# A change to a kernel

A Trainium2 kernel in raw Bass. Each change is traced through the code before it is run; then its result is given, and at the end why.

## The inputs

From the reference program:

~~~python
D_MODEL = 1024
BATCH = 1
SEQ = 256
DEPTH = 2
HEAD_DIM = 64
N_HEADS = D_MODEL // HEAD_DIM
SB_HEADS = N_HEADS // 2
NSA_HEADS = N_HEADS - SB_HEADS
NSA_KV_GROUPS = 2
FOX_HEADS = N_HEADS
CMP_LEN = 32
CMP_STRIDE = 16
SEL_LEN = 64
SEL_TOP = 16
WINDOW = 512
N_BRANCH = 3
Q_BLOCK = 128
ROPE_THETA = 500000.0
ROT_DIM = HEAD_DIM // 4
D_FF = 256 * ((8 * D_MODEL // 3 + 255) // 256)
CONV_WIDTH = 3
NORM_EPS = 1e-6
N_EVEN = (DEPTH + 1) // 2
N_ODD = DEPTH // 2
SB_W = SB_HEADS * HEAD_DIM
NSA_QW = NSA_HEADS * HEAD_DIM
NSA_KVW = NSA_KV_GROUPS * HEAD_DIM
EVEN_SPLITS = (SB_W, SB_W, SB_W, NSA_QW) + (NSA_KVW,) * 6 + (NSA_HEADS * N_BRANCH,)
EVEN_IN = sum(EVEN_SPLITS)
FOX_W = FOX_HEADS * HEAD_DIM
ODD_SPLITS = (FOX_W, FOX_W, FOX_W, FOX_HEADS)
ODD_IN = sum(ODD_SPLITS)
N_A_LAYERS = DEPTH // 2
N_B_LAYERS = DEPTH - N_A_LAYERS
D_FF_2 = 2816
A_HEADS = 8
A_KEY_DIM = 128
A_VAL_DIM = D_MODEL // A_HEADS
A_FORGET_DIM = A_HEADS * A_KEY_DIM
A_CHUNK = 64
B_GROUPS = 3
def setup_inputs(seed=0):
    out = dict(first_inputs(seed))
    for name, value in second_inputs(seed + 1).items():
        if name != "x":
            out[name + "_2"] = value
    return out
def setup_inputs(seed=0):
    import zlib
    import numpy as np
    out = dict(_drawn_inputs(seed))
    spreads = {}
    factors = {'ev_cmp_pos_k': 8.0, 'ffn_conv_b': 3.286, 'k_gain_2': 4.075, 'b_q_gain_2': 3.897}
    for name, (base, spread) in spreads.items():
        noise = np.random.default_rng([zlib.crc32(name.encode()), seed]).standard_normal(out[name].shape)
        drawn = base * np.exp(spread * noise) if base else spread * noise
        out[name] = jnp.asarray(drawn.astype(out[name].dtype))
    for name, factor in factors.items():
        out[name] = (out[name] * factor).astype(out[name].dtype)
    return out
~~~

## The kernel

This version passes the check below. Parts that the changes do not touch are left out, as marked.

~~~python
import math
from contextlib import ExitStack
import numpy as np
import concourse.bass as bass
from concourse import mybir
P = 128
T = 256
D = 1024
KT = D // P
DFF = 2816
CW = 256
NJ = DFF // CW
# ... lines 13 to 15 left out
DH = 64
# ... lines 17 to 30 left out
def constants():
    c = {}
    idx = np.arange(P)
# ... lines 34 to 58 left out
    c["sb_negkeep"] = np.where(keep, -1.0, 0.0).astype(np.float32)
    c["sb_bias"] = np.where(keep, 0.0, NEG).astype(np.float32)
    c["suffix"] = (idx[:, None] >= idx[None, :]).astype(np.float32)
    tpos = (np.arange(2)[None, :, None] * P + idx[:, None, None])
    ok = (np.arange(N_CMP) * 16 + 31)[None, None, :] <= tpos
    c["cmp_bias"] = np.where(ok, 0.0, NEG).astype(np.float32).reshape(P, 2 * N_CMP)
    c["cmp_keep"] = ok.astype(np.float32).reshape(P, 2 * N_CMP)
    lv = [np.eye(P, dtype=bool)]
    for b in (64, 32, 16, 8, 4, 2, 1):
        s, t = idx[:, None] // b, idx[None, :] // b
        lv.append((s % 2 == 0) & (t == s + 1))
    c["level"] = np.stack(lv, 1).astype(np.float32).reshape(P, 8 * P)
# ... lines 71 to 79 stand in the diff
    msk = np.zeros((16, 3, 384), np.float32)
    for g, (w, dil) in enumerate(((128, 1), (512, 4), (2048, 16))):
        okd = (dist >= 0) & (dist <= w) & (dist % dil == 0)
        dd = np.clip(dist, 0, w).astype(np.int32)
        large = 16 + (np.log(np.maximum(dd, 1) / 16) / math.log(2048 / 16) * 16).astype(np.int32)
        bucket = np.where(dd < 16, dd, np.minimum(large, 31))
        hot[bucket[okd], g, u[okd]] = 1.0
        msk[:, g, :] = np.where(okd, 0.0, NEG)[None, :]
    c["hot"] = hot.reshape(32, 3 * 384)
    c["rel_mask"] = msk.reshape(16, 3 * 384)
    packed = {"ident": c["ident"]}
# ... lines 91 to 104 left out
def build(nc, A, out, plan=PLAN):
    ctx = ExitStack()
    with ctx:
        names = [0]
        def sb(name, shape, dt=F32):
            return ctx.enter_context(nc.sbuf_tensor(name, shape, dt))
        def sem(name):
            return ctx.enter_context(nc.semaphore(name))
        ring = [sb(f"ring{i}", [P, 2048]) for i in range(RING)]
        x = sb("x", [P, KT, T])
        hi = [sb(f"hi{i}", [P, 2048], F32R) for i in range(RING)]
# ... lines 116 to 123 stand in the diff
        convv = sb("convv", [P, 2, CONV_ROWS])
        eps_c, one_c = sb("eps_c", [P, 1]), sb("one_c", [P, 1])
        mean_d = sb("mean_d", [P, P])
        zero16 = sb("zero16", [1, P], BF16)
        ident = sb("ident", [P, P])
        bank = [ctx.enter_context(nc.psum_tensor(f"bank{i}", [P, 512], F32)) for i in range(8)]
        arena = sb("arena", [P, ARENA])
        top = [0]
        def take(*shape, at=None):
            n = int(np.prod(shape))
            o = top[0] if at is None else at
            top[0] = o + n
            assert top[0] <= ARENA, top[0]
            v = arena[:, o:o + n]
            if len(shape) == 2:
                return v.rearrange("p (a b) -> p a b", a=shape[0])
            if len(shape) == 3:
                return v.rearrange("p (a b c) -> p a b c", a=shape[0], b=shape[1])
            return v
# ... lines 143 to 159 left out
        lo_ok = {"V": sem("lo_ok_v"), "P": sem("lo_ok_p")}
        xh_new = sem("xh_new")
        gh_ok = sem("gh_ok")
        chunk_mul = sem("chunk_mul")
# ... lines 164 to 183 left out
        def cols(w, c0, n=CW):
            return ("cols", w, c0, n)
        W = {
            "ev_in": A["ev_w_in"], "ev_out": A["ev_w_out"], "od_in": A["od_w_in"], "od_out": A["od_w_out"],
            "hg_in": A["a_w_in_2"], "hg_out": A["a_w_out_2"], "kv": A["w_kv_2"], "dq": A["b_w_q_2"],
            "do": A["b_w_o_2"],
        }
        ffn_in = {"conv0": A["ffn_w_in"][0], "conv1": A["ffn_w_in"][1]}
        ffn_out = {"conv0": A["ffn_w_out"][0], "conv1": A["ffn_w_out"][1]}
        for i in range(4):
            ffn_in[f"glu{i}"] = A["ffn_w_in_2"][i // 2, i % 2]
            ffn_out[f"glu{i}"] = A["ffn_w_out_2"][i // 2, i % 2]
# ... lines 196 to 202 stand in the diff
            "kv": [cols("kv", CW * c) for c in range(24)],
            "dilated": [cols("dq", CW * c) for c in range(12)] + [cols("do", CW * c) for c in range(4)],
            "final": [],
        }
        info = {}
        n_chunk = n_y = n_x = n_ff = n_st = n_xg = n_sq = 0
        def prep(block, y):
            nonlocal n_x, n_st, n_xg, n_sq
# ... lines 211 to 270 left out
        def split_hi(act, n, it=0):
            act.wait_ge(chunk_in[n % RING], 16 * (n // RING + 1) + 16 * (CHUNKS_TURN // RING) * it)
            if n >= RING:
                act.wait_ge(chunk_mul, n - RING + 1 + CHUNKS_TURN * it)
            nc.scalar.activation(hi[n % RING][:, 0:words[n]], ring[n % RING][:, 0:words[n]], ACT.Copy).then_inc(hi_ok, 1)
        def split_lo(eng, ns, n, it=0):
            eng.wait_ge(hi_ok, n + 1 + CHUNKS_TURN * it)
            w = words[n]
            ns.tensor_tensor(lo[n % RING][:, 0:w], ring[n % RING][:, 0:w], hi[n % RING][:, 0:w].bitcast(F32),
                             ALU.subtract).then_inc(lo_ok[lo_by[n]], 1)
        def hi_until(act, n):
            while done_hi[0] <= min(n, total_chunks - 1):
                split_hi(act, done_hi[0])
                done_hi[0] += 1
        def lo_until(dve, n):
            while done_lo[0] <= min(n, total_chunks - 1):
                if lo_by[done_lo[0]] == "V":
                    split_lo(dve, nc.vector, done_lo[0])
                done_lo[0] += 1
        def alpha(b):
            return 0.5 if b.startswith("glu") else 1.0
        before = {plan[i + 1] if i + 1 < len(plan) else "end": plan[i] for i in range(len(plan))}
        def slot(n, width=CW, of=None):
            return (ring if of is None else of)[n % RING][:, 0:KT * width].rearrange("p (k n) -> p k n", k=KT)
        def product(out_, lh, ll, rh, rl, start, stop, **kw):
            nc.tensor.matmul(out_, lh, rh, start=start, stop=False, **kw)
            nc.tensor.matmul(out_, lh, rl, start=False, stop=False, **kw)
            return nc.tensor.matmul(out_, ll, rh, start=False, stop=stop, **kw)
        class Soft:
            def __init__(self, tag, units, ns, att, pt, nm, rr, copies):
                self.units, self.ns, self.att, self.pt, self.nm, self.rr = units, ns, att, pt, nm, rr
                self.lag = 3 if ns == 1 else 2
                self.nr = len(att)
                self.copies = copies
                self.before = {"pe": {}, "dve": {}, "act": {}}
                self.qk = sem(tag + "_qk")
                self.masked = sem(tag + "_masked")
                self.max = sem(tag + "_max")
                self.exp = sem(tag + "_exp")
                self.rec = sem(tag + "_rec")
                self.p = sem(tag + "_p")
                self.turned = sem(tag + "_turned")
                self.ptok = sem(tag + "_pt")
                self.pv = sem(tag + "_pv")
                self.oh = sem(tag + "_oh")
                self.o = sem(tag + "_o")
        def soft_pe(pe, s):
            U, ns = len(s.units), s.ns
            def pv(w):
                u, g = divmod(w, ns)
                un = s.units[u]
                ob, pb = bank[6 + un["pair"] % 2], un["pb"]
                pe.wait_ge(s.ptok, w + 1)
                if un["first"] and pb == 0 and g == 0 and un["pair"] >= 2:
                    pe.wait_ge(s.o, un["pair"] - 1)
# ... lines 326 to 332 left out
                nc.tensor.matmul(ob[pb:pb + DH, P:T], sub["v"][1], q[:, T:384], start=False,
                                 stop=un["last"] and g == ns - 1, skip_group_check=True).then_inc(s.pv, 1)
            for i in range(U + s.lag):
                if i in s.before["pe"]:
                    s.before["pe"][i](pe)
                if i < U:
                    if s.units[i].get("ready") is not None:
                        pe.wait_ge(*s.units[i]["ready"])
                    for g in range(ns):
# ... lines 342 to 346 left out
                        cum = s.units[i].get("cum")
# ... lines 348 to 356 left out
                if j >= 0:
                    pe.wait_ge(s.p, j + 1)
                    for g in range(ns):
# ... lines 360 to 362 left out
                        B = bank[3 + w % 2]
# ... lines 364 to 366 left out
                        nc.tensor.transpose(B[:, T:384], e[:, P:T], ident[:, :]).then_inc(s.turned, 1)
# ... lines 368 to 370 left out
        def soft_dve(dve, s):
            U, ns = len(s.units), s.ns
            nrec = [0]
            def weights(u):
                un = s.units[u]
                dve.wait_ge(s.exp, u + 1)
                r = s.rr[:, u % 4, 2:4]
                nc.vector.reciprocal(r, s.rr[:, u % 4, 0:2]).then_inc(s.rec, 1)
                nrec[0] += 1
                dve.wait_ge(s.rec, nrec[0])
                if un.get("gate") is not None:
                    nc.vector.tensor_tensor(r, r, un["gate"], ALU.mult).then_inc(s.rec, 1)
                    nrec[0] += 1
                    dve.wait_ge(s.rec, nrec[0])
                e = s.att[u % s.nr]
                nc.vector.tensor_scalar(e[:, :, 0:T], e[:, :, 0:T], s.rr[:, u % 4, 3:4], None, ALU.mult)
                nc.vector.tensor_scalar(e[:, :, T:384], e[:, :, T:384], s.rr[:, u % 4, 2:3], None,
                                        ALU.mult).then_inc(s.p, 1)
            def pair_low(u):
                if u >= 0 and s.units[u]["last"] and s.units[u]["pb"] == DH:
                    pair = s.units[u]["pair"]
                    dve.wait_ge(s.oh, pair + 1)
                    h, l, src = s.copies(pair, bank[6 + pair % 2][:, 0:T])
                    nc.vector.tensor_tensor(l, src, h.bitcast(F32), ALU.subtract).then_inc(s.o, 1)
            for i in range(U + 1):
                if i in s.before["dve"]:
                    s.before["dve"][i](dve)
                if i >= s.lag + 2:
                    pair_low(i - s.lag - 2)
                if i < U:
                    un = s.units[i]
                    if i >= s.nr:
                        dve.wait_ge(s.turned, ns * (i - s.nr + 1))
                    e = s.att[i % s.nr]
                    if un.get("wait") is not None:
                        dve.wait_ge(*un["wait"])
                    for g in range(ns):
# ... lines 408 to 412 left out
                            nc.vector.scalar_tensor_tensor(e[:, g, 0:T], S[:, 0:T], un["cq"][1], add[:, 0:T],
                                                           ALU.add, ALU.add)
                            nc.vector.scalar_tensor_tensor(e[:, g, T:384], S[:, T:384], un["cq"][0], add[:, T:384],
                                                           ALU.add, ALU.add).then_inc(s.masked, 1)
                        else:
                            nc.vector.tensor_tensor(e[:, g, :], S[:, 0:384], add, ALU.add).then_inc(s.masked, 1)
                    dve.wait_ge(s.masked, (i + 1) * ns)
                    nm = s.nm[:, i % 4, :]
                    nc.vector.tensor_reduce(nm[:, 1:2], e[:, :, 0:T], AXXY, ALU.max, negate=True)
                    nc.vector.tensor_reduce(nm[:, 0:1], e[:, :, T:384], AXXY, ALU.max, negate=True).then_inc(s.max, 1)
                if i >= 1:
                    weights(i - 1)
            for u in range(U - 1 - s.lag, U):
                pair_low(u)
        def soft_act(act, s):
            U, ns = len(s.units), s.ns
            def pair_out(u):
                un = s.units[u]
                if un["last"] and un["pb"] == DH:
                    act.wait_ge(s.pv, ns * (u + 1))
                    h, _, src = s.copies(un["pair"], bank[6 + un["pair"] % 2][:, 0:T])
                    nc.scalar.activation(h, src, ACT.Copy).then_inc(s.oh, 1)
            for i in range(U + s.lag):
                if i in s.before["act"]:
                    s.before["act"][i](act)
                u = i - 1
                if 0 <= u < U:
                    act.wait_ge(s.max, u + 1)
                    e = s.att[u % s.nr]
                    nc.scalar.activation(e[:, :, 0:T], e[:, :, 0:T], ACT.Exp, bias=s.nm[:, u % 4, 1:2],
                                         accum_out=s.rr[:, u % 4, 1:2])
                    nc.scalar.activation(e[:, :, T:384], e[:, :, T:384], ACT.Exp, bias=s.nm[:, u % 4, 0:1],
                                         accum_out=s.rr[:, u % 4, 0:1]).then_inc(s.exp, 1)
# ... lines 446 to 448 left out
                if j >= 0:
                    for g in range(ns):
                        w = j * ns + g
                        act.wait_ge(s.turned, w + 1)
                        if w >= 3:
                            act.wait_ge(s.pv, w - 2)
                        nc.scalar.activation(s.pt[w % 3], bank[3 + w % 2][:, 0:384], ACT.Copy).then_inc(s.ptok, 1)
# ... lines 456 to 463 left out
        def pe_chunk(pe, n, B, mode, width=CW, first=None, tiles=None):
            wait_split(pe, n)
            wh, wl = slot(n, width, hi), slot(n, width, lo)
            last = None
            if mode == "fm":
                for e in range(0, width, P):
                    m = min(P, width - e)
                    for k in range(KT):
                        if first is not None and e == 0 and k % 2 == 0:
                            pe.wait_ge(xg_new, first + k // 2 + 1)
                        if tiles is not None and e == 0:
                            tiles(k)
                        last = product(B[0:m, (e // P) * T:(e // P + 1) * T], wh[:, k, e:e + m], wl[:, k, e:e + m],
                                       xh[:, k, :], xl[:, k, :], k == 0, k == KT - 1)
            elif mode == "tm":
                for t in range(2):
                    tt = slice(t * P, (t + 1) * P)
                    for k in range(KT):
                        last = product(B[:, t * CW:t * CW + width], xh[:, k, tt], xl[:, k, tt], wh[:, k, :], wl[:, k, :],
                                       k == 0, k == KT - 1)
            last.then_inc(chunk_mul, 1)
        def pe_residual(pe, b, n0, tiles):
            for i in range(4):
                pe_chunk(pe, n0 + i, bank[4 + i], "fm", tiles=tiles if i == 0 else None)
        def first_xg(b):
            return info[b]["prep"]["xg0"]
        def ff_in(pe, j, par, n, F, first, it=None):
            if first is None:
                pe.wait_ge(ff_read, 2 * (F + j))
            for h in range(2):
                wait_split(pe, n + h, it)
                wh, wl = slot(n + h, of=hi), slot(n + h, of=lo)
                B = bank[2 * par + h]
# ... lines 497 to 503 left out
                last.then_inc(chunk_mul, 1)
        def ff_out(pe, j, par, n, F, it=None, tail=False):
# ... lines 506 to 516 left out
            last.then_inc(chunk_mul, 1)
# ... lines 518 to 537 left out
        def dve_ff_step(dve, b, j, par, F, first, conv, it=None):
# ... lines 539 to 545 left out
            rs2 = rs_b[:, :].unsqueeze(1).broadcast_to([P, 2, T])
            dve.wait_ge(chunk_mul, c_of)
            ga = bank[2 * par][:, :].rearrange("p (e t) -> p e t", e=2)
            ub = bank[2 * par + 1][:, :].rearrange("p (e t) -> p e t", e=2)
            dst = ff_a[:, par, :, 2:2 + T] if conv is not None else ff_c[:, par, :, :]
            nc.vector.tensor_tensor(dst, ga, rs2, ALU.mult).then_inc(ff_read, 1)
            nc.vector.tensor_tensor(ff_b[:, par, :, :], ub, rs2, ALU.mult).then_inc(ff_read, 1)
# ... lines 553 to 576 left out
            nc.vector.tensor_tensor(ff_g[:, par, :, :], ff_s[:, par, :, :], ff_b[:, par, :, :],
                                    ALU.mult).then_inc(ff_prod, 1)
            dve.wait_ge(gh_ok, F + j + 1)
            nc.vector.tensor_tensor(gl[:, par, :, :], ff_g[:, par, :, :], gh[:, par, :, :].bitcast(F32),
                                    ALU.subtract).then_inc(ff_act, 1)
# ... lines 582 to 706 left out
        def make_even():
            top[0] = 0
            SQ, SK, NQ = take(4, T), take(4, T), take(4, T)
            KD = take(4, T)
            KRAW, KCR = take(2, T), take(16)
            KCV = take(2, T)
# ... lines 713 to 723 left out
            LK, AZ = take(8, 384), take(8, 384)
            top[0] = m0
            att = [take(1, 384) for _ in range(6)]
            pt = [take(384) for _ in range(3)]
            NM, RR = take(4, 2), take(4, 4)
# ... lines 729 to 734 left out
            pj_fm, pj_tm = sem("ev_fm"), sem("ev_tm")
# ... lines 736 to 757 left out
            units = []
            for h in range(8):
                g, pb = h // 4, (h % 2) * DH
                for br in range(2):
                    un = {"pair": h // 2, "pb": pb, "first": br == 0, "last": br == 1,
# ... lines 763 to 769 left out
            soft = Soft("nsa", units, 1, att, pt, NM, RR,
# ... lines 771 to 775 left out
            def pe_part(pe):
                for c in range(12):
# ... lines 778 to 784 left out
                    B = bank[c % 4]
# ... lines 786 to 823 left out
                def sb_scores(h):
                    pb = (h % 2) * DH
                    k, q, B = SK[pb:pb + DH, h // 2, :], SQ[pb:pb + DH, h // 2, :], bank[h]
# ... lines 827 to 846 left out
                for i, h in enumerate(sb_heads):
                    pe.wait_ge(lk_ok, i + 1)
                    B, L = bank[h], LK[:, h, :]
# ... lines 850 to 855 left out
                for i, h in enumerate(sb_heads):
                    pb = (h % 2) * DH
                    pe.wait_ge(a_ok, i + 1)
                    O, L = bank[h - h % 2][pb:pb + DH, :], LK[:, h, :]
# ... lines 860 to 864 left out
                for h in range(8):
                    pb = (h % 2) * DH
# ... lines 867 to 880 left out
                pe_residual(pe, "even", n0 + 12, lambda k: pe.wait_ge(soft.o, k - 3) if k >= 4 else None)
            def dve_part(dve):
                dve.wait_ge(const_in, 16)
                nc.vector.memset(ONES[:, :], 1.0).then_inc(ones_ok, 1)
                def rs2(n=2):
                    return rs_b[:, :].unsqueeze(1).broadcast_to([P, n, T])
                for c in range(11):
# ... lines 888 to 890 left out
                    dve.wait_ge(chunk_mul, n0 + c + 1)
                    B = bank[c % 4][:, :].rearrange("p (e t) -> p e t", e=2)
                    if c in (0, 1, 6, 7):
                        dst, s = (SQ if c < 2 else NQ)[:, 2 * (c % 2):2 * (c % 2) + 2, :], DH ** -0.5
                    elif c < 4:
                        dst, s = SK[:, 2 * (c - 2):2 * (c - 2) + 2, :], 1.0
                    elif c == 8:
                        dst, s = KCV, 1.0
                    else:
                        nc.vector.tensor_tensor(KRAW[:, c - 9, :], B[:, 0, :], rs_b[:, :], ALU.mult).then_inc(pj_fm, 1)
                        continue
                    nc.vector.scalar_tensor_tensor(dst, B, s, rs2(), ALU.mult, ALU.mult).then_inc(pj_fm, 1)
# ... lines 903 to 907 left out
                dve.wait_ge(pj_fm, 7)
# ... lines 909 to 918 left out
                for i, (src, buf, n, g) in enumerate(ropes):
# ... lines 920 to 925 left out
                    nc.vector.tensor_tensor(t, bank[i % 4][:, 0:n], sin, ALU.mult).then_inc(rope, 1)
                    nc.vector.tensor_tensor(buf, src if g is None else bank[i % 4][:, T:T + n], cos,
                                            ALU.mult).then_inc(rope, 1)
                    dve.wait_ge(rope, 3 * i + 2)
                    nc.vector.tensor_tensor(buf, buf, t, ALU.add).then_inc(rope, 1)
                for i, h in enumerate(sb_heads):
# ... lines 932 to 935 left out
                    nc.vector.tensor_tensor(LK[:, h, :], LK[:, h, :], C["sb_negkeep"][:, :], ALU.mult).then_inc(lk_ok, 1)
# ... lines 937 to 946 left out
                for i, p in enumerate(h // 2 for h in sb_heads[::2]):
                    dve.wait_ge(sb_o, i + 1)
                    nc.vector.tensor_tensor(xl[:, p, :], bank[2 * p][:, 0:T], xh[:, p, :].bitcast(F32),
                                            ALU.subtract).then_inc(sb_ol, 1)
# ... lines 951 to 968 left out
                nc.vector.tensor_tensor(cp, cs, CM[:, :].unsqueeze(2).broadcast_to([P, 16, N_CMP]),
                                        ALU.mult).then_inc(c_p, 1)
                soft_dve(dve, soft)
            def act_part(act):
                act.dma_start(consts, A["consts_even"]).then_inc(const_in, 16)
# ... lines 974 to 978 left out
                for i in range(2):
                    act.dma_start(PE_[32 * i:32 * i + 32, :], A["cmp_pos"][:, i * P:(i + 1) * P]).then_inc(cmp_in, 16)
                act.wait_ge(rs_new, info["even"]["st"])
                for c in (4, 5, 9, 10, 11):
                    hi_until(act, n0 + c + 2)
                    act.wait_ge(chunk_mul, n0 + c + 1)
# ... lines 985 to 994 left out
                    last.then_inc(pj_tm, 1)
                hi_until(act, n0 + 14)
                for i, h in enumerate(sb_heads):
                    act.wait_ge(z_mm, i + 1)
                    nc.scalar.activation(AZ[:, h, :], bank[h][:, 0:384], ACT.Abs).then_inc(z_abs, 1)
                    if i % 4 == 3:
                        act.wait_ge(z_abs, i + 1)
                        half = AZ[:, h - 3:h + 1, :]
                        nc.scalar.activation(half, half, ACT.Exp, scale=-1.0).then_inc(z_exp, 1)
# ... lines 1004 to 1010 left out
                for i, p in enumerate(h // 2 for h in sb_heads[::2]):
                    act.wait_ge(sb_pv, 2 * i + 2)
                    nc.scalar.activation(xh[:, p, :], bank[2 * p][:, 0:T], ACT.Copy).then_inc(sb_o, 1)
                act.wait_ge(c_v, 3)
                cs = CS[:, :, 0:N_CMP]
                nc.scalar.activation(cs, cs, ACT.Exp).then_inc(c_e, 1)
                act.wait_ge(c_t, 1)
                for i in range(4):
                    nc.scalar.activation(PTC[0:N_CMP, 2 * i:2 * i + 2, :], bank[i][0:N_CMP, :].rearrange(
                        "p (h t) -> p h t", h=2), ACT.Copy).then_inc(c_pt, 1)
                soft_act(act, soft)
            return {"pe": pe_part, "dve": dve_part, "act": act_part}
# ... lines 1023 to 1029 stand in the diff
            pt = [take(384) for _ in range(3)]
# ... lines 1031 to 1069 stand in the diff
                dve.wait_ge(chunk_mul, n0 + 1)
                dve.wait_ge(small_in, 16 * 3)
# ... lines 1072 to 1102 stand in the diff
                act.wait_ge(f_lin, 1)
                nc.scalar.activation(AB[0:16, :], LF[0:16, :], ACT.Abs).then_inc(f_abs, 1)
                act.wait_ge(f_abs, 1)
                nc.scalar.activation(AB[0:16, :], AB[0:16, :], ACT.Exp, scale=-1.0).then_inc(f_abs, 1)
# ... lines 1107 to 1122 stand in the diff
            LV = [take(8, T) for _ in range(2)]
            V = take(2, D)
            SA, SBt = take(8, T), take(8, P)
            LB, OML = take(8), take(8)
            OSQ, RN, OT = FP, LV[0], LV[1]
            consts, C, const_in = block_consts("hgrn")
            mean_e = take(P)
            mean_ok = sem("hg_mean_ok")
            pj_fm, pj_tm = sem("hg_fm"), sem("hg_tm")
            lb_d, lb_s, lb_o = sem("hg_lb_d"), sem("hg_lb_s"), sem("hg_lb_o")
            sig, gate, lnf, silu, cum = sem("hg_sig"), sem("hg_gate"), sem("hg_ln"), sem("hg_silu"), sem("hg_cum")
# ... lines 1134 to 1146 left out
            def level_pe(pe, l):
# ... lines 1148 to 1153 left out
                for i, (kind, lv, t, hh) in enumerate(by_level[l]):
# ... lines 1155 to 1157 left out
                    B = bank[4 + g % 3]
# ... lines 1159 to 1169 left out
            def pe_part(pe):
                done = 0
                for c in range(16):
                    if c == 2:
                        pe_stats(pe, "hgrn")
                    if c >= 4:
                        pe.wait_ge(pj_fm, min(c - 3, 12))
# ... lines 1177 to 1183 left out
                pe.wait_ge(pj_tm, 4)
# ... lines 1185 to 1198 left out
                pe_residual(pe, "hgrn", n0 + 16, lambda k: pe.wait_ge(o_l, k // 2 + 1))
            def dve_part(dve):
                rs2 = rs_b[:, :].unsqueeze(1).broadcast_to([P, 2, T])
                nc.vector.memset(mean_e[:, :], 1.0 / P).then_inc(mean_ok, 1)
                def evac(c):
                    lo_until(dve, n0 + c + 2)
                    dve.wait_ge(chunk_mul, n0 + c + 1)
                    B = bank[c % 4][:, :].rearrange("p (e t) -> p e t", e=2)
                    dst = (FP, Q, GG)[c // 4][:, 2 * (c % 4):2 * (c % 4) + 2, :]
                    nc.vector.tensor_tensor(dst, B, rs2, ALU.mult).then_inc(pj_fm, 1)
                nc.vector.tensor_tensor(LB[:, :], vecs[:, ROW_LB:ROW_LB + 8], vecs[:, ROW_LB + 8:ROW_LB + 16],
                                        ALU.subtract).then_inc(lb_d, 1)
                dve.wait_ge(lb_s, 1)
                nc.vector.tensor_scalar(OML[:, :], LB[:, :], -1.0, 1.0, ALU.mult, ALU.add).then_inc(lb_o, 1)
# ... lines 1213 to 1215 left out
                for hd in range(8):
# ... lines 1217 to 1219 left out
                    nc.vector.tensor_scalar(KK[:, hd, :], KK[:, hd, :], OML[:, hd:hd + 1], None,
                                            ALU.mult).then_inc(gate, 1)
# ... lines 1222 to 1224 left out
                for hd in range(8):
                    nc.vector.tensor_tensor_scan(FP[:, hd, :], one_c[:, :].broadcast_to([P, T]), SG[:, hd, :], 0.0, ALU.mult,
                                                 ALU.add).then_inc(cum, 1)
                dve.wait_ge(cum, 8)
                evac(8)
                def diff(l):
# ... lines 1231 to 1236 left out
                    nc.vector.tensor_tensor(lv[:, :, 0, :], ref, cv[:, :, 0, :], ALU.subtract).then_inc(d_k, 1)
                def keys(l):
# ... lines 1239 to 1242 left out
                    nc.vector.tensor_tensor(lv[:, :, 0, :], lv[:, :, 0, :], kv[:, :, 0, :], ALU.mult).then_inc(l_k, 1)
                def take_out(l):
                    for i, (kind, lv, t, hh) in enumerate(by_level[l]):
                        g = first_of[l] + i
                        dve.wait_ge(l_mm, g + 1)
                        B = bank[4 + g % 3][:, :].rearrange("p (h t) -> p h t", h=4)
                        hs = slice(4 * hh, 4 * hh + 4)
                        dst = SBt[:, hs, :] if t and kind != "cross" else SA[:, hs, 0:P]
# ... lines 1251 to 1270 left out
                def outputs_low(p):
                    dve.wait_ge(o_h, p + 1)
                    two = slice(2 * p, 2 * p + 2)
                    nc.vector.tensor_tensor(xl[:, two, :], OT[:, two, :], xh[:, two, :].bitcast(F32),
                                            ALU.subtract).then_inc(o_l, 1)
                for p in range(4):
                    dve.wait_ge(o_rn, 5 + p)
                    dst = OT[:, 2 * p:2 * p + 2, :]
                    nc.vector.scalar_tensor_tensor(dst, bank[p][:, :].rearrange("p (e t) -> p e t", e=2),
                                                   vecs[:, ROW_OUT_GAIN:ROW_OUT_GAIN + 1], RN[:, 2 * p:2 * p + 2, :],
                                                   ALU.mult, ALU.mult).then_inc(o_n, 1)
# ... lines 1282 to 1286 left out
            def act_part(act):
# ... lines 1288 to 1327 left out
                for p in range(4):
                    act.wait_ge(o_rn, p + 1)
                    nc.scalar.activation(RN[:, 2 * p:2 * p + 2, :], RN[:, 2 * p:2 * p + 2, :], ACT.Exp,
                                         scale=-0.5).then_inc(o_rn, 1)
# ... lines 1332 to 1334 left out
            def pool_part(pool):
                for l in range(8):
                    b, buf = blocks[l], LV[l % 2]
                    cv = FP[:, :, :].rearrange("p h (n two b) -> p (h n) two b", two=2, b=b)
                    lv = buf[:, :, :].rearrange("p h (n two b) -> p (h n) two b", two=2, b=b)
                    qv = Q[:, :, :].rearrange("p h (n two b) -> p (h n) two b", two=2, b=b)
                    ref = cv[:, :, 1, 0:1].broadcast_to([P, 8 * T // (2 * b), b])
                    pool.wait_ge(cum, 8)
                    if l >= 2:
                        pool.wait_ge(l_mm, first_of[l])
                    nc.gpsimd.tensor_tensor(lv[:, :, 1, :], cv[:, :, 1, :], ref, ALU.subtract).then_inc(d_q, 1)
                    pool.wait_ge(silu, 4)
                    pool.wait_ge(l_e, l + 1)
                    nc.gpsimd.tensor_tensor(lv[:, :, 1, :], lv[:, :, 1, :], qv[:, :, 1, :], ALU.mult).then_inc(l_q, 1)
# ... lines 1349 to 1351 left out
        def make_head_norm(tag, dst, gain, tmp_sq, tmp_r, block_c, reverse=False):
# ... lines 1353 to 1363 left out
            def pe_part(pe):
# ... lines 1365 to 1378 left out
            def dve_part(dve):
                rs2 = rs_b[:, :].unsqueeze(1).broadcast_to([P, 2, T])
                for c in range(12):
                    lo_until(dve, n0 + c + 2)
                    dve.wait_ge(chunk_mul, n0 + c + 1)
                    B = bank[c % 4][:, :].rearrange("p (e t) -> p e t", e=2)
                    d2, r2 = dst[:, 2 * c:2 * c + 2, :], rs2
                    if reverse:
                        d2, B, r2 = turned_round(d2), *(v.rearrange("p e (a b) -> p e a b", a=2) for v in (B, rs2))
# ... lines 1388 to 1400 left out
            def act_part(act):
# ... lines 1402 to 1413 left out
        def make_kv():
# ... lines 1415 to 1420 left out
            small_in, rel_mm, rel_ok, v_ok = sem("kv_small_in"), sem("kv_rel_mm"), sem("kv_rel_ok"), sem("kv_v")
            def pe_part(pe):
# ... lines 1423 to 1441 left out
            def dve_part(dve):
# ... lines 1443 to 1452 left out
            def act_part(act):
                act.dma_start(HOT[0:32, :, :], A["hot"].rearrange("b (g u) -> b g u", g=3)).then_inc(small_in, 16)
                act.dma_start(RM[0:16, :, :], A["rel_mask"].rearrange("b (g u) -> b g u", g=3)).then_inc(small_in, 16)
                act.dma_start(RB[0:32, :], A["rel_bias"]).then_inc(small_in, 16)
# ... lines 1457 to 1460 left out
                for c in range(12, 24):
                    hi_until(act, n0 + c + 2)
                    act.wait_ge(chunk_mul, n0 + c + 1)
# ... lines 1464 to 1472 left out
        def make_dilated():
# ... lines 1474 to 1483 left out
            pt = [take(384) for _ in range(3)]
            att = [take(3, 384), take(3, 384), att2]
            REL = [take(3, 384) for _ in range(2)]
            NM, RR, QG = take(4, 2), take(4, 4), take(3)
            def copies(p, y):
# ... lines 1489 to 1494 left out
            units = []
            for h in range(16):
                pb = (h % 2) * DH
# ... lines 1498 to 1502 left out
            soft = Soft("dil", units, 3, att, pt, NM, RR, copies)
# ... lines 1504 to 1512 left out
            def pe_part(pe):
# ... lines 1514 to 1516 left out
                pe_residual(pe, "dilated", n0 + 12, lambda k: pe.wait_ge(soft.o, k + 1))
            def dve_part(dve):
                nc.vector.tensor_scalar(QG[:, :], vecs[:, ROW_QG:ROW_QG + 3], DH ** -0.5, None, ALU.mult).then_inc(qg_ok, 1)
# ... lines 1520 to 1522 left out
            def act_part(act):
                act_n(act)
                soft_act(act, soft)
            def pool_part(pool):
                pool.wait_ge(rel_sent, 16)
                pool.wait_ge(s["lin"], 1)
                for h in range(16):
                    if h >= 2:
                        pool.wait_ge(soft.masked, 3 * (h - 1))
                    for lo, n, u0 in ((0, T, 0), (T, P, P)):
                        src = bass.AP(tensor=rel_rows.tensor, offset=h * 1152 + u0, ap=[[1, P], [384, 3], [1, n]])
                        pool.dma_start(REL[h % 2][:, :, lo:lo + n], src).then_inc(rel_in[h % 2], 16)
            return {"pe": pe_part, "dve": dve_part, "act": act_part, "pool": pool_part}
        makers = {"even": make_even, "fox": make_fox, "hgrn": make_hgrn, "kv": make_kv, "dilated": make_dilated}
        parts = {b: makers[b]() for b in plan if b in makers}
        block = ctx.enter_context(nc.Block())
        @block.sync
        def _(sp):
            sp.dma_start(ident[:, :], A["ident"]).then_inc(first_in, 16)
            sp.dma_start(vec_in[0:VEC_ROWS, 0, :], A["vec_rows"]).then_inc(first_in, 16)
            for l in range(2):
                sp.dma_start(vec_in[0:CONV_ROWS, 1 + l, :], A["conv_rows"][l]).then_inc(first_in, 16)
            sp.dma_start(x_rows, A["x"].rearrange("(a p) d -> p a d", p=P)).then_inc(x_tok, 16)
# ... lines 1546 to 1580 left out
        def _(act):
# ... lines 1582 to 1590 left out
            for t in range(2):
                for h in range(2):
                    act.wait_ge(vec_t, 4 + 2 * t + h)
                    nc.scalar.activation(sq[:, 4 * t + 2 * h:4 * t + 2 * h + 2, :], bank[2 * t + h][:, :].rearrange(
                        "p (e t) -> p e t", e=2), ACT.Copy).then_inc(sq_new, 1)
# ... lines 1596 to 1599 left out
        def _(pool):
            for b in plan:
                n = info[b]["c0"]
                if b in ffn_in:
                    with pool.Fori(0, LOOPED) as i:
                        for s in range(2):
                            split_lo(pool, nc.gpsimd, n + 4 + 3 * s, i)
                    for c in range(n + 4 + CHUNKS_TURN * LOOPED, n + 3 * NJ):
# ... lines 1608 to 1617 stand in the diff
            pe.wait_ge(first_in, 16 * 4)
            for l in range(3):
                rows = VEC_ROWS if l == 0 else CONV_ROWS
                last = nc.tensor.transpose(bank[l][:, 0:rows], vec_in[0:rows, l, :], ident[0:rows, 0:rows])
                last.then_inc(vec_t, 1)
            pe.wait_ge(x_tok, 16)
            for b in range(4):
                for e in range(2):
                    for t in range(2):
                        d = 2 * b + e
                        last = nc.tensor.transpose(bank[4 + b][:, e * T + t * P:e * T + (t + 1) * P],
                                                   x_rows[:, t, d * P:(d + 1) * P], ident[:, :])
# ... lines 1630 to 1647 left out
        def _(dve):
            nc.vector.memset(one_c[:, :], 1.0).then_inc(ff_read, 2)
            nc.vector.memset(eps_c[:, :], EPS).then_inc(const_set, 1)
            nc.vector.memset(mean_d[:, :], 1.0 / D).then_inc(const_set, 1)
# ... lines 1652 to 1703 left out
~~~

## The check

Each version is built for the chip and then run in the instruction-level simulator with its race detector on. The run must end, and the outputs must be finite and agree with the reference within bounds. A version can fail by a data race, a semaphore race, a deadlock, NaN or inf, wrong values, a read of memory that it has not written, or a refusal by the build. The simulator fills memory that was never written with NaN and refuses most reads of bytes that still belong to an earlier tile. The race detector takes semaphore waits and drains, with what follows from them, as order. Queue order serves between TensorE's matmuls and transposes, except in the row-tile case below; on another engine it does not order a compute instruction's write after an earlier compute instruction's read, whatever the distance. It also counts as data races, when nothing orders them, two engines on one PSUM bank and 32-partition quadrant, reads included; two matmuls from different row tiles of one tiling mode into one bank and quadrant; and two Pool instructions in which different Q7 cores both read or both write the same 16 partitions, the cores being counted from each operand's start partition. A wait on an engine's compute instruction covers its earlier compute instructions. Most reads of SBUF or PSUM bytes last written under another tensor's name are refused, padding included.

## Change 1, to the kernel above

~~~diff
--- before.py
+++ after.py
@@ -71,9 +71,9 @@
     c["block64"] = ((idx[:, None] // DH == idx[None, :] // DH) / np.float32(DH)).astype(np.float32)
     sel = np.zeros((P, 16, P), np.float32)
     sel[np.arange(16), np.arange(16)] = -1.0
-    sel[DH + np.arange(16), np.arange(16)] = -1.0
+    sel[32 + np.arange(16), np.arange(16)] = -1.0
     c["selneg"] = sel.reshape(P, 16 * P)
-    c["dup16"] = (idx[None, :] % DH == idx[:16, None]).astype(np.float32)
+    c["dup16"] = (idx[None, :] == idx[:16, None] + 32 * (idx[None, :] >= 32)).astype(np.float32)
     u = np.arange(384)
     dist = 255 - u
     hot = np.zeros((32, 3, 384), np.float32)
@@ -116,8 +116,9 @@
         lo = [sb(f"lo{i}", [P, 2048], F32R) for i in range(RING)]
         xh = sb("xh", [P, KT, T], F32R)
         xl = sb("xl", [P, KT, T], F32R)
-        gh = sb("gh", [P, 2, 2, T], F32R)
-        gl = sb("gl", [P, 2, 2, T], F32R)
+        gg = sb("gg", [P, 2, 2, 2, T], F32R)
+        gh, gl = gg[:, 0], gg[:, 1]
+        cum_r = sb("cum_r", [P, T], F32R)
         rs_b = sb("rs_b", [P, T])
         std_c, rs_c = sb("std_c", [P, 2]), sb("rs_c", [P, 2])
         vecs = sb("vecs", [P, VEC_ROWS])
@@ -196,7 +197,7 @@
         streams = {
             "even": [cols("ev_in", CW * c) for c in range(11)] + [cols("ev_in", 2816, 24)]
             + [cols("ev_out", CW * c) for c in range(4)],
-            "fox": [cols("od_in", 3072, 16)] + [cols("od_in", CW * c) for c in range(12)]
+            "fox": [cols("od_in", 3072, 16)] + [cols("od_in", D * m + CW * g) for g in range(4) for m in range(3)]
             + [cols("od_out", CW * c) for c in range(4)],
             "hgrn": [cols("hg_in", c0 + CW * c) for c0 in (D, 0, 3 * D, 2 * D) for c in range(4)]
             + [cols("hg_out", CW * c) for c in range(4)],
@@ -1023,7 +1024,8 @@
         def make_fox():
             top[0] = 0
             Q, KF, V = take(8, T), take(8, T), take(2, D)
-            SEL, CUM2, CQ = take(2048), take(T), take(2, 16)
+            SEL_IN = take(2048)
+            sel_r = gg[:, :, :, :, :].rearrange("p a b c t -> p (a b c t)")
             LF, AB, CUM, BF = take(T), take(T), take(T), take(1)
             D16 = take(P)
             att = [take(1, 384) for _ in range(6)]
@@ -1031,39 +1033,87 @@
             NM, RR = take(4, 2), take(4, 4)
             consts, C, const_in = block_consts("fox")
             pj_fm, pj_tm = sem("fx_fm"), sem("fx_tm")
-            small_in = sem("fx_small_in")
+            small_in, sel_ok = sem("fx_small_in"), sem("fx_sel_ok")
             f_lin, f_abs, f_log, f_cum = sem("fx_lin"), sem("fx_abs"), sem("fx_log"), sem("fx_cum")
-            cum_t, cum_ok = sem("fx_cum_t"), sem("fx_cum_ok")
+            cum_t, cum_hi, cum_ok = sem("fx_cum_t"), sem("fx_cum_hi"), sem("fx_cum_ok")
             n0 = info["fox"]["c0"]
+            rs2 = rs_b[:, :].unsqueeze(1).broadcast_to([P, 2, T])
             units = []
             for h in range(16):
                 pb = (h % 2) * DH
                 units.append({"pair": h // 2, "pb": pb, "first": True, "last": True,
-                              "cq": [CQ[:, t, h:h + 1] for t in range(2)],
-                              "cum": (SEL[pb:pb + DH, h * P:(h + 1) * P], CUM2[pb:pb + DH, :]),
+                              "cum": (sel_r[:, h * P:(h + 1) * P], cum_r[:, :]),
                               "subs": [{"q": Q[pb:pb + DH, h // 2, :], "k": KF[pb:pb + DH, h // 2, :],
                                         "v": [V[:, t, h * DH:(h + 1) * DH] for t in range(2)],
                                         "add": C["causal"][:, :]}]})
             soft = Soft("fox", units, 1, att, pt, NM, RR, lambda p, y: (xh[:, p, :], xl[:, p, :], y))
+            def group_of(c):
+                return divmod(c - 1, 3)
+            def chunk_at(i):
+                return 4 + 3 * (i // 4) + i % 4 if i < 12 and i % 4 < 3 else None
+            def pe_project(pe, c):
+                g, m = group_of(c - 1)
+                if m < 2:
+                    pe.wait_ge(pj_fm, 1 + 2 * g + m + 1)
+                else:
+                    pe.wait_ge(pj_tm, g + 1)
+                pe_chunk(pe, n0 + c, bank[5], "tm" if group_of(c)[1] == 2 else "fm")
+            def dve_project(dve, c, B):
+                g, m = group_of(c)
+                dve.wait_ge(chunk_mul, n0 + c + 1)
+                dst, scale = (Q, DH ** -0.5) if m == 0 else (KF, 1.0)
+                nc.vector.scalar_tensor_tensor(dst[:, 2 * g:2 * g + 2, :], B[:, :].rearrange("p (e t) -> p e t", e=2),
+                                               scale, rs2, ALU.mult, ALU.mult).then_inc(pj_fm, 1)
+            def act_project(act, c, B):
+                g = group_of(c)[0]
+                act.wait_ge(chunk_mul, n0 + c + 1)
+                for t in range(2):
+                    last = nc.scalar.activation(V[:, t, g * CW:(g + 1) * CW], B[:, t * CW:(t + 1) * CW],
+                                                ACT.Copy, scale=rs_c[:, t:t + 1])
+                last.then_inc(pj_tm, 1)
+            def pe_between(i):
+                def run(pe):
+                    g = i // 4
+                    if i % 4 == 0:
+                        pe.wait_ge(pj_fm, 3 + 2 * g)
+                        pe.wait_ge(pj_tm, 1 + g)
+                    if chunk_at(i) is not None:
+                        pe_project(pe, chunk_at(i))
+                return run
+            def dve_between(i):
+                def run(dve):
+                    c = chunk_at(i)
+                    if c is not None:
+                        lo_until(dve, n0 + c + 2)
+                        if group_of(c)[1] < 2:
+                            dve_project(dve, c, bank[5])
+                    elif i == 12:
+                        lo_until(dve, n0 + 15)
+                return run
+            def act_between(i):
+                def run(act):
+                    c = chunk_at(i)
+                    if c is not None:
+                        hi_until(act, n0 + c + 2)
+                        if group_of(c)[1] == 2:
+                            act_project(act, c, bank[5])
+                    elif i == 12:
+                        hi_until(act, n0 + 15)
+                return run
+            soft.before["pe"] = {i: pe_between(i) for i in range(16)}
+            soft.before["dve"] = {i: dve_between(i) for i in range(13)}
+            soft.before["act"] = {i: act_between(i) for i in range(13)}
             def pe_part(pe):
-                for c in range(13):
+                for c in range(4):
                     if c == 2:
                         pe_stats(pe, "fox")
-                    if c >= 4:
-                        pe.wait_ge(pj_fm, min(c - 3, 9))
-                        if c - 4 >= 9:
-                            pe.wait_ge(pj_tm, c - 12)
-                    pe_chunk(pe, n0 + c, bank[c % 4], "tm" if c >= 9 else "fm", 16 if c == 0 else CW,
+                    pe_chunk(pe, n0 + c, bank[c], "tm" if c == 3 else "fm", 16 if c == 0 else CW,
                              first_xg("fox") if c == 0 else None)
                 pe.wait_ge(f_cum, 1)
                 pe.wait_ge(small_in, 16 * 3)
                 nc.tensor.matmul(bank[4][:, 0:T], D16[0:16, :], CUM[0:16, :], start=True, stop=True).then_inc(cum_t, 1)
-                for t in range(2):
-                    last = nc.tensor.transpose(bank[5][:, t * 16:(t + 1) * 16], CUM[0:16, t * P:(t + 1) * P],
-                                               ident[0:16, 0:16])
-                last.then_inc(cum_t, 1)
-                pe.wait_ge(cum_ok, 2)
-                pe.wait_ge(pj_tm, 4)
+                pe.wait_ge(cum_ok, 1)
+                pe.wait_ge(sel_ok, 1)
                 soft_pe(pe, soft)
                 pe_residual(pe, "fox", n0 + 13, lambda k: pe.wait_ge(soft.o, k + 1))
             def dve_part(dve):
@@ -1072,31 +1122,25 @@
                 nc.vector.tensor_tensor(LF[0:16, :], bank[0][0:16, 0:T], rs_b[0:16, :], ALU.mult).then_inc(pj_fm, 1)
                 dve.wait_ge(pj_fm, 1)
                 nc.vector.tensor_scalar(LF[0:16, :], LF[0:16, :], BF[0:16, :], None, ALU.add).then_inc(f_lin, 1)
-                rs2 = rs_b[:, :].unsqueeze(1).broadcast_to([P, 2, T])
-                for c in range(1, 9):
-                    lo_until(dve, n0 + c + 2)
-                    dve.wait_ge(chunk_mul, n0 + c + 1)
-                    B = bank[c % 4][:, :].rearrange("p (e t) -> p e t", e=2)
-                    i = c - 1
-                    dst, s = (Q[:, 2 * i:2 * i + 2, :], DH ** -0.5) if i < 4 else (KF[:, 2 * i - 8:2 * i - 6, :], 1.0)
-                    nc.vector.scalar_tensor_tensor(dst, B, s, rs2, ALU.mult, ALU.mult).then_inc(pj_fm, 1)
-                lo_until(dve, n0 + 15)
+                lo_until(dve, n0 + 3)
+                dve_project(dve, 1, bank[1])
                 dve.wait_ge(f_abs, 3)
                 nc.vector.scalar_tensor_tensor(LF[0:16, :], LF[0:16, :], 0.0, AB[0:16, :], ALU.min,
                                                ALU.subtract).then_inc(f_log, 1)
                 dve.wait_ge(f_log, 1)
                 nc.vector.tensor_tensor_scan(CUM[0:16, :], one_c[0:16, :].broadcast_to([16, T]), LF[0:16, :], 0.0, ALU.mult,
                                              ALU.add).then_inc(f_cum, 1)
-                dve.wait_ge(cum_t, 1)
-                nc.vector.tensor_copy(CUM2[:, :], bank[4][:, 0:T]).then_inc(cum_ok, 1)
-                dve.wait_ge(cum_t, 2)
-                nc.vector.tensor_copy(CQ[:, :, :], bank[5][:, 0:32].rearrange("p (t h) -> p t h", t=2)).then_inc(cum_ok, 1)
-                dve.wait_ge(cum_ok, 2)
+                lo_until(dve, n0 + 4)
+                dve_project(dve, 2, bank[2])
+                lo_until(dve, n0 + 5)
+                dve.wait_ge(cum_hi, 1)
+                nc.vector.tensor_tensor(cum_r[32:48, :], bank[4][32:48, 0:T], cum_r[32:48, :].bitcast(F32),
+                                        ALU.subtract).then_inc(cum_ok, 1)
                 dve.wait_ge(const_in, 16)
                 soft_dve(dve, soft)
             def act_part(act):
                 act.dma_start(consts, A["consts_fox"]).then_inc(const_in, 16)
-                act.dma_start(SEL[:, :], A["selneg"]).then_inc(small_in, 16)
+                act.dma_start(SEL_IN[:, :], A["selneg"]).then_inc(small_in, 16)
                 act.dma_start(BF[0:16, :], A["b_f"]).then_inc(small_in, 16)
                 act.dma_start(D16[0:16, :], A["dup16"]).then_inc(small_in, 16)
                 hi_until(act, n0 + 3)
@@ -1107,16 +1151,16 @@
                 act.wait_ge(f_abs, 2)
                 nc.scalar.activation(AB[0:16, :], AB[0:16, :], ACT.Ln, bias=one_c[0:16, :]).then_inc(f_abs, 1)
                 act.wait_ge(rs_new, info["fox"]["st"])
-                for c in range(9, 13):
-                    hi_until(act, n0 + c + 2)
-                    act.wait_ge(chunk_mul, n0 + c + 1)
-                    for t in range(2):
-                        last = nc.scalar.activation(V[:, t, (c - 9) * CW:(c - 8) * CW], bank[c % 4][:, t * CW:(t + 1) * CW],
-                                                    ACT.Copy, scale=rs_c[:, t:t + 1])
-                    last.then_inc(pj_tm, 1)
-                hi_until(act, n0 + 15)
+                hi_until(act, n0 + 5)
+                act_project(act, 3, bank[3])
+                act.wait_ge(cum_t, 1)
+                nc.scalar.activation(cum_r[:, :], bank[4][:, 0:T], ACT.Copy).then_inc(cum_hi, 1)
                 soft_act(act, soft)
-            return {"pe": pe_part, "dve": dve_part, "act": act_part}
+            def pool_part(pool):
+                pool.wait_ge(small_in, 16 * 3)
+                pool.wait_ge(chunk_mul, n0)
+                nc.gpsimd.tensor_copy(sel_r[:, :], SEL_IN[:, :]).then_inc(sel_ok, 1)
+            return {"pe": pe_part, "dve": dve_part, "act": act_part, "pool": pool_part}
         def make_hgrn():
             top[0] = 0
             FP, SG, KK, Q, GG = (take(8, T) for _ in range(5))
@@ -1608,10 +1652,12 @@
                         if lo_by[c] == "P":
                             split_lo(pool, nc.gpsimd, c)
                 elif b in parts:
+                    if b == "fox":
+                        parts[b]["pool"](pool)
                     for c in range(n, n + len(streams[b])):
                         if lo_by[c] == "P":
                             split_lo(pool, nc.gpsimd, c)
-                    if "pool" in parts[b]:
+                    if b != "fox" and "pool" in parts[b]:
                         parts[b]["pool"](pool)
         @block.tensor
         def _(pe):
~~~

### Trace

1. The diff, in order.
   - `selneg`/`dup16`: the second copy moves from rows 64–79 to rows 32–47.
   - `gg` replaces `gh` and `gl`, which become its halves; `cum_r` [P,T] is new.
   - The fox stream is now ordered group by group, with q, k, v per group.
   - In `make_fox`, `SEL_IN` is staged, `sel_r` is laid over `gg`, and CUM2 and CQ go. Units lose `cq`, and `cum` spans 128 rows.
   - `pe_project`, `dve_project`, `act_project` and the `before` hooks use bank 5, `pj_fm` and `pj_tm`.
   - The PE, DVE and ACT parts keep only chunks 0–3 before the softmax. The hi/lo split of cum goes through bank 4, `cum_hi` and `cum_ok`.
   - A Pool part copies the selector into `gg`; the Pool body runs it before fox's low splits.

2. Constants. For idx < 32, `dup16` is 1 where idx == i, and for idx >= 32 where idx == i + 32. Bank 4 therefore gets cum in rows 0–15 and 32–47 and zeros elsewhere. `sel` has -1 at rows h and 32+h of block h, so a 128-row product gives -(hi + lo) for head h. Dropping `cq` removes a constant along each query row. The row maximum is taken afterwards, so the softmax is unaffected. This agrees.

3. Who writes `cum_r` and `sel_r` before the first read? ACT writes all 128 rows of `cum_r` after `cum_t` 1. DVE waits `cum_hi` 1 and rewrites rows 32–47 with bank 4 minus hi, so the two engines do not meet in bank 4. PE waits `cum_ok` 1 and `sel_ok` 1. Pool reads `SEL_IN` in SBUF after `small_in` 48 and writes SBUF, which is legal for GpSimd. Both buffers are complete under their own names.

4. Does Pool overwrite `gg` while conv0 still uses it? `pool.wait_ge(chunk_mul, n0)` is met only when every chunk before fox is multiplied, the last ff_out reads of gh and gl included. The next gh write follows an ff product, which follows PE's multiplication of a conv1 chunk and so all fox matmuls. The Trainium skill (TensorE page) states that matmuls start and complete in program order. Closed.

5. Chunk arithmetic. Chunk 1+3g+m holds columns D*m + CW*g. `group_of(4)` = (1,0), `group_of(6)` = (1,2), `group_of(12)` = (3,2). `chunk_at` gives 4,5,6 at i=0,1,2, then 7,8,9 at 4,5,6 and 10,11,12 at 8,9,10. Unit i reads Q row i//2, and group g fills rows 2g and 2g+1, which serve units 4g to 4g+3. At i=12, PE waits for `pj_fm` 9 and `pj_tm` 4; the counts are 1+8 = 9 and 4. These match.

6. Is bank 5 free between projections? Chunk 5 waits `pj_fm` >= 1+2+0+1 = 4, which chunk 4's evacuation supplies. Chunk 6 waits 5. Chunk 7 waits `pj_tm` 2, from chunk 6. Chunk 12 waits `pj_fm` 1+6+1+1 = 9, from chunk 11. Each projection follows the preceding evacuation. The score bank choice is left out (lines 342–346). Banks 0–3 are evacuated before i=0 through `pj_fm` 3 and `pj_tm` 1, and bank 4 through `cum_ok`.

7. Could the hooks deadlock? At i=0, DVE asks for low 6 and hence high 6, which ACT makes in its own hook 0. With a ring of 3 that needs `chunk_mul` n0+4, that is chunk 3, already issued. At i=1 high 7 needs chunk 4, done at PE i=0. At i=6 high 11 needs chunk 8, done at PE i=5. At i=12 high 15 needs chunk 12, done at i=10. The new Pool part waits only on earlier chunks and on DMAs that ACT issues at the head of its part. No cycle appears.

8. What do the moved projections read? `pe_chunk` multiplies `xh[:, k, :], xl[:, k, :]` for k 0..7 in "fm", and `xh[:, k, tt]` in "tm". Chunks 4–12 now do this inside `soft_pe`, at i = 0 to 10. Who writes xh and xl in that interval? The softmax was built with `lambda p, y: (xh[:, p, :], xl[:, p, :], y)`. In `pair_out`, ACT does `h, _, src = s.copies(...)` and `nc.scalar.activation(h, src, ACT.Copy).then_inc(s.oh, 1)`. In `pair_low`, DVE subtracts into `xl[:, p, :]`. These are the same tensors that hold the input of the block's projections.

9. Timing of the first such write. Unit 1 (head 1, pb 64, last) closes pair 0. ACT waits `s.pv` 2 only, then overwrites `xh[:, 0, :]`. Transposes of unit j fall at PE i=j+3, so the value product of unit 1 comes around i=4 or 5; the exact line is left out. DVE reaches `pair_low(1)` at i = 1+3+2 = 6 and writes `xl[:, 0, :]` after `oh` 1. PE still has chunk 9 at i=6 and chunks 10, 11, 12 at i = 8, 9, 10. All read k=0 in both tensors.

10. Does any wait separate them? Before chunk 9, PE waits `pj_fm` 7, incremented by DVE after chunk 8 in its hook 5, and DVE's `pair_low(1)` comes later. Nothing makes ACT's `pair_out(1)` wait for chunk 9 or later: its wait is `pv` 2, which PE signals before those chunks. So ACT's write of `xh[:, 0, :]` and PE's reads for the next projection are both released after `pv` 2 with nothing between them. DVE's xl write at i=6 needs `oh` 1, while its hook 6 has no projection wait, because chunk 9 is a v chunk evacuated by ACT. That write is unordered with chunk 9's reads of xl too.

11. Was this protected before? The old PE part ran all thirteen chunks and waited `pj_tm` 4 before `soft_pe`, so every reader of xh finished before the first pair output. That separation goes with the removed loop. Later pairs repeat the conflict: pair 1 ends with unit 3, two iterations on, while chunks 10–12 remain.

12. Weighing. The selector, cum split, bank 5 and counters close. The attention output stored into xh/xl while chunks of groups 2 and 3 still read them is present on every schedule. Wherever ACT's write does precede a projection, as with chunk 12, Q, K and V also come out wrong, but that shows only in the final comparison. The race detector meets the unordered SBUF accesses on xh and xl first, so a data race is the forecast.

Verdict before the run: it fails with a data race (chance of passing: 4 in 100).

### Result

The version failed with a data race.

~~~text
RaceCondition: Single-core race (core 0)
WRITE(xh) without proper synchronization with prior op READ(xh) which is PE instruction #3234, but this WRITE is only synchronized with PE instructions through #3232.
Prior Instruction I-5833 :  PE Matmult out=[dt.float32@bank5_set:[[512, 128], [1, 256]]] in=[dt.float32r@lo1_set:[[2048, 128], [1, 256]], dt.float32r@xh_set:[[2048, 128], [1, 128]]] start_tensor_calc=False stop_tensor_calc=False tile_size=(128, 128) tile_position=(0, 0) 
Current Instruction I-1340 : ACT Activation wait:S[fox_pv]>=2 out=[dt.float32r@xh_set:[[2048, 128], [1, 256]]] in=[dt.float32@bank6_set:[[512, 128], [1, 256]], 0, 1, 0] func=ActivationFunctionType.Copy  update:S[fox_oh]++1
~~~

## Trying a fix

Steps 8 to 10 found it. PE #3234 is a "tm" projection matmul of `xh` with `lo1` into `bank5`; ACT's I-1340 is the `pair_out` copy, whose `fox_pv` 2 orders it only through PE #3232. Finishing all projections before ACT's iteration 5 supplies the missing order without another buffer.

~~~diff
--- before.py
+++ after.py
@@ -1050,6 +1050,6 @@
             def group_of(c):
                 return divmod(c - 1, 3)
-            def chunk_at(i):
-                return 4 + 3 * (i // 4) + i % 4 if i < 12 and i % 4 < 3 else None
+            def chunks_at(i):
+                return range(4 + 2 * i, min(6 + 2 * i, 13))
             def pe_project(pe, c):
                 g, m = group_of(c - 1)
@@ -1078,25 +1078,23 @@
                         pe.wait_ge(pj_fm, 3 + 2 * g)
                         pe.wait_ge(pj_tm, 1 + g)
-                    if chunk_at(i) is not None:
-                        pe_project(pe, chunk_at(i))
+                    for c in chunks_at(i):
+                        pe_project(pe, c)
                 return run
             def dve_between(i):
                 def run(dve):
-                    c = chunk_at(i)
-                    if c is not None:
+                    for c in chunks_at(i):
                         lo_until(dve, n0 + c + 2)
                         if group_of(c)[1] < 2:
                             dve_project(dve, c, bank[5])
-                    elif i == 12:
+                    if i == 12:
                         lo_until(dve, n0 + 15)
                 return run
             def act_between(i):
                 def run(act):
-                    c = chunk_at(i)
-                    if c is not None:
+                    for c in chunks_at(i):
                         hi_until(act, n0 + c + 2)
                         if group_of(c)[1] == 2:
                             act_project(act, c, bank[5])
-                    elif i == 12:
+                    if i == 12:
                         hi_until(act, n0 + 15)
                 return run
~~~

Hooks 0 to 3 take chunks 4-5, 6-7, 8-9 and 10-11, and hook 4 takes 12. ACT then waits `chunk_mul` n0+13 before any `pair_out`, likely no earlier than iteration 5; DVE's `xl` write follows through `oh`. Bank 5's evacuation counts keep their chunk order. In each hook, high c+2 needs chunk c-1 only, so no wait cycle appears. Left-out score lines, or a hidden later fault, are the remaining risk. Chance of passing: 85 in 100.

The patched version passed the check.

The run confirms that chunk 12 multiplied by hook 4 orders the `xh` and `xl` stores after their readers, and that no count deadlocks; the patched version was not run on a chip. It cures the fault. It gives up projections in iterations 5 to 10. "needs chunk c-1 only" omits `act.wait_ge(chunk_in[n % RING], ...)`. Iteration 5 rests on left-out lines. The softmax's `copies` lambda, with a holding buffer, is another place.

## Why change 1 failed

The rule comes from the message and the code: a wait on `pv` covers the matmuls up to its value product and orders no later one. Before the change, the loop ran all thirteen chunks and waited `pj_tm` 4 before `soft_pe`, so no projection came later.

A chip would be harmed too. Chunk 12 waits `pj_fm` 9, which DVE raises in hook 9, after its `pair_low(1)` at i=6 has waited `oh` 1. It therefore reads attention output as input (values not run).

The trace in hindsight. Steps 8 to 10 decided it, and they hold: same tensors, late projections, and a `pv` wait that covers none of them.

Step 7's "ring of 3" is a guess, since RING is not printed. Step 9's "around i=4 or 5" rests on left-out lines, as does ACT's place for `pair_out(1)`. The message shows that store unordered with the matmul but does not give its iteration.

The xl race of step 10 was not reported. The patched version removes it as well: `pair_low` waits `oh`, which ACT raises after its wait for chunk 12.

To carry over. When projections move into a softmax loop, list every projection that reads the old input, and check that each in-loop store to that tensor is ordered after the last of them to read the bytes it overwrites, not merely after its own value product.
